# A change to a kernel

A Trainium2 kernel in Tile for eight cores. Each change is traced through the code before it is run; then its result is given, and at the end why.

## The inputs

From the reference program:

~~~python
D_MODEL = 1024
BATCH = 1
SEQ = 1024
DEPTH = 1
NSA_HEADS = 8
NSA_KV_GROUPS = 2
NSA_GROUP = NSA_HEADS // NSA_KV_GROUPS
NSA_HEAD_DIM = 64
ROPE_DIM = NSA_HEAD_DIM // 4
ROPE_THETA = 500000.0
CMP_BLOCK = 32
CMP_STRIDE = 16
CMP_HIDDEN = 256
SLC_BLOCK = 64
SLC_TOPK = 16
WINDOW = 512
Q_BLOCK = 128
RET_HEADS = 4
RET_QK_DIM = 128
RET_V_DIM = 256
RET_CHUNK = 128
RET_ROPE_THETA = 10000.0
D_FF = 2816
CONV_WIDTH = 3
EPS = 1e-6
NEG = -1e30
NSA_Q_W = NSA_HEADS * NSA_HEAD_DIM
NSA_KV_W = NSA_KV_GROUPS * NSA_HEAD_DIM
RET_QK_W = RET_HEADS * RET_QK_DIM
RET_V_W = RET_HEADS * RET_V_DIM
IN_SPLITS = (NSA_Q_W, 6 * NSA_KV_W, 3 * NSA_HEADS, RET_QK_W, RET_QK_W, RET_V_W, RET_V_W, 2 * D_MODEL)
IN_PROJ_W = sum(IN_SPLITS)
kernel_name = 'hybrid_nsa_retention_convffn'
_drawn_inputs = setup_float32
def setup_float32(seed: int = 0) -> dict:
    key = jax.random.key(0)
    ks = jax.random.split(key, 20)
    f32 = jnp.float32
    L = DEPTH
    def nrm(k, shape, fan_in):
        return jax.random.normal(k, shape, f32) * (fan_in ** -0.5)
    def gain(k, shape):
        return 1.0 + 0.02 * jax.random.normal(k, shape, f32)
    return {
        'x': jax.random.normal(ks[0], (BATCH, SEQ, D_MODEL), f32),
        'norm_mix_w': gain(ks[1], (L, D_MODEL)),
        'w_in': nrm(ks[2], (L, D_MODEL, IN_PROJ_W), D_MODEL),
        'cmp_pe_k': 0.02 * jax.random.normal(ks[3], (L, CMP_BLOCK, NSA_HEAD_DIM), f32),
        'cmp_w1_k': nrm(ks[4], (L, CMP_BLOCK * NSA_HEAD_DIM, CMP_HIDDEN), CMP_BLOCK * NSA_HEAD_DIM),
        'cmp_w2_k': nrm(ks[5], (L, CMP_HIDDEN, NSA_HEAD_DIM), CMP_HIDDEN),
        'cmp_pe_v': 0.02 * jax.random.normal(ks[6], (L, CMP_BLOCK, NSA_HEAD_DIM), f32),
        'cmp_w1_v': nrm(ks[7], (L, CMP_BLOCK * NSA_HEAD_DIM, CMP_HIDDEN), CMP_BLOCK * NSA_HEAD_DIM),
        'cmp_w2_v': nrm(ks[8], (L, CMP_HIDDEN, NSA_HEAD_DIM), CMP_HIDDEN),
        'w_nsa_branch': nrm(ks[9], (L, NSA_Q_W, D_MODEL), NSA_Q_W),
        'ret_gn_w': gain(ks[10], (L, RET_HEADS, RET_V_DIM)),
        'w_ret_branch': nrm(ks[11], (L, RET_V_W, D_MODEL), RET_V_W),
        'w_mix_out': nrm(ks[12], (L, D_MODEL, D_MODEL), D_MODEL),
        'norm_ffn_w': gain(ks[13], (L, D_MODEL)),
        'w_ffn_up': nrm(ks[14], (L, D_MODEL, 2 * D_FF), D_MODEL),
        'ffn_conv_w': nrm(ks[15], (L, CONV_WIDTH, 2 * D_FF), CONV_WIDTH),
        'ffn_conv_b': 0.01 * jax.random.normal(ks[16], (L, 2 * D_FF), f32),
        'w_ffn_down': nrm(ks[17], (L, D_FF, D_MODEL), D_FF),
        'norm_final_w': gain(ks[18], (D_MODEL,)),
    }
def setup_float32(seed=0):
    import zlib
    import numpy as np
    out = dict(_drawn_inputs(seed))
    spreads = {}
    factors = {'norm_mix_w': 3.577,
     'cmp_pe_k': 64.0,
     'cmp_pe_v': 64.0,
     'ret_gn_w': 8.0,
     'norm_ffn_w': 11.746,
     'ffn_conv_b': 24.031,
     'norm_final_w': 8.435}
    for name, (base, spread) in spreads.items():
        noise = np.random.default_rng([zlib.crc32(name.encode()), seed]).standard_normal(out[name].shape)
        drawn = base * np.exp(spread * noise) if base else spread * noise
        out[name] = jnp.asarray(drawn.astype(out[name].dtype))
    for name, factor in factors.items():
        out[name] = (out[name] * factor).astype(out[name].dtype)
    return out
def setup_inputs():
    return {k: jnp.asarray(v).astype(jnp.bfloat16) for k, v in setup_float32(0).items()}
~~~

## The kernel

This version passes the check below.

~~~python
import numpy as np
import ml_dtypes
from contextlib import ExitStack
import concourse.bass as bass
import concourse.tile as tile
from concourse import mybir
BF = mybir.dt.bfloat16
F32 = mybir.dt.float32
ACT = mybir.ActivationFunctionType
ALU = mybir.AluOpType
AX = mybir.AxisListType
NPBF = ml_dtypes.bfloat16
S = 1024
EPS = 1e-6
NEG = -1e30
FF = 352
GROUPS = [list(range(8))]
def input_shard_spec():
    q = ("core_b", "hbm")
    return {
        "cmp_w1_k": (None, None, q),
        "cmp_w1_v": (None, None, q),
        "cmp_w2_k": (None, q, None),
        "cmp_w2_v": (None, q, None),
    }
def _rope(dim, theta):
    half = dim // 2
    inv = np.power(np.float32(theta), -np.arange(half, dtype=np.float32) / half)
    ang = np.arange(S, dtype=np.float32)[:, None] * inv[None, :].astype(np.float32)
    return np.cos(ang).astype(np.float64), np.sin(ang).astype(np.float64)
def _tables():
    ident = np.eye(128)
    p = np.arange(128)
    diag = np.where(p[None, :] > p[:, None], NEG, 0.0)
    far = np.where(p[None, :] <= p[:, None], NEG, 0.0)
    swap_r = np.zeros((128, 128))
    for d in range(64):
        swap_r[d + 64, d] = -1.0
        swap_r[d, d + 64] = 1.0
    causal01 = (p[None, :] >= p[:, None]).astype(np.float64)
    t = np.arange(S)
    c = np.arange(128)
    cmp_ok = (16 * c[None, :] + 31 <= t[:, None]) & (c[None, :] < 63)
    cmp_bias = np.where(cmp_ok, 0.0, NEG)
    cmp_tc = cmp_bias[:, 0:64].reshape(8, 128, 64).transpose(1, 0, 2).reshape(128, 512)
    masks = np.concatenate([diag, diag.T, far, far.T, swap_r, causal01, cmp_tc], axis=1)
    cn, sn = _rope(16, 500000.0)
    rope_n = np.concatenate([cn, cn, -sn, sn], axis=1).reshape(8, 128, 32).transpose(1, 0, 2)
    cr, sr = _rope(128, 10000.0)
    cr = np.concatenate([cr.T, cr.T], 0)
    sr = np.concatenate([sr.T, sr.T], 0)
    ret = np.zeros((4, 4, 128, S))
    for h in range(4):
        lg = np.log1p(-np.exp2(-5.0 - h))
        qd = np.exp(lg * t)[None, :]
        kd = np.exp(-lg * t)[None, :] * (128.0 ** -0.5)
        ret[h, 0], ret[h, 1] = cr * qd, sr * qd
        ret[h, 2], ret[h, 3] = cr * kd, sr * kd
    pick = np.zeros((3, 64, S))
    for b in range(3):
        pick[b, b] = 1.0
    valid0 = (p >= 31).astype(np.float32)[:, None]
    return dict(
        ident=ident.astype(NPBF), masks=masks.astype(NPBF), cmp_ct=cmp_bias.T.astype(NPBF).copy(),
        rope_n=rope_n.astype(np.float32).copy(), ret=ret.reshape(4, 4 * 128, S).astype(NPBF),
        valid0=valid0, pick=pick.astype(NPBF),
    )
def kernel(tc, ins, outs):
    nc = tc.nc
    T = {k: nc.inline_tensor(v, name="tab_" + k) for k, v in _tables().items()}
    x = ins["x"][0]
    w_in = ins["w_in"][0].rearrange("(k p) c -> p k c", p=128)
    out = outs[0][0]
    pid = nc.sync.snap(nc.sync.partition_id())
    grp = nc.sync.snap(pid // 4)
    rh = nc.sync.snap(pid // 2)
    vpid = nc.vector.snap(nc.vector.partition_id())
    vg4 = nc.vector.snap((vpid // 4) * 4)
    vg = nc.vector.snap(vpid // 4)
    vp2 = nc.vector.snap((vpid // 2) * 2)
    mm = nc.tensor.matmul
    V, A, PE = nc.vector, nc.scalar, nc.tensor
    D = nc.sync.dma_start
    DA = nc.scalar.dma_start
    K = tc.keep_in_program_order
    def KD(**k):
        return K(D(**k))
    def KA(**k):
        return K(DA(**k))
    es = ExitStack()
    with tc.manual_schedule(engines={mybir.EngineType.PE}), es:
        W = es.enter_context(tc.sbuf_pool(name="W", bufs=1))
        psA = es.enter_context(tc.psum_pool(name="psA", bufs=4))
        psB = es.enter_context(tc.psum_pool(name="psB", bufs=1))
        psC = es.enter_context(tc.psum_pool(name="psC", bufs=2))
        psD = es.enter_context(tc.psum_pool(name="psD", bufs=1))
        def bank(shape=(128, 512), dt=F32):
            return psA.tile(list(shape), dt, name="bank", tag="bank")
        def fbank(shape=(128, 512), dt=F32):
            return psB.tile(list(shape), dt, name="fbank", tag="fbank")
        def cbank(shape=(128, 512), dt=F32):
            return psC.tile(list(shape), dt, name="cbank", tag="cbank")
        def dbank(shape=(128, 512), dt=F32):
            return psD.tile(list(shape), dt, name="dbank", tag="dbank")
        def exchange(dst, src, pat, how):
            with tc.collective(replica_groups=GROUPS, shared_outs=[dst], sems=1) as cc:
                (recv,) = cc.sems
                inc = cc.remote_dma_broadcast_einops(dst, src, remote_sem=recv, **{how: pat})
                cc.wait_inc(recv, inc, acquire=[dst])
        def allgather(dst, src):
            exchange(dst, src, "R p f -> S p R f", "repeat")
        def gather(pairs):
            with tc.collective(replica_groups=GROUPS, shared_outs=[d for d, _ in pairs], sems=len(pairs)) as cc:
                incs = [cc.remote_dma_broadcast_einops(d, s_, remote_sem=sem, repeat="R p f -> S p R f") for (d, s_), sem in zip(pairs, cc.sems)]
                for (d, _), sem, inc in zip(pairs, cc.sems, incs):
                    cc.wait_inc(sem, inc, acquire=[d])
        def wt(shape, name, dt=BF, pool=None, **k):
            return (pool or W).tile(list(shape), dt, name=name, **k)
        ident = wt([128, 128], "ident")
        msk = wt([128, 6 * 128 + 512], "msk")
        m_diag, m_diagT, m_far, m_farT, swap_r, causal01 = (msk[:, z * 128:(z + 1) * 128] for z in range(6))
        cmp_tc = msk[:, 768:1280].rearrange("p (i c) -> p i c", c=64)
        wret = wt([128, 8, 1024], "wret", tag="wret")
        wnsa = wt([128, 4, 1024], "wnsa")
        wmix = wt([128, 8, 1024], "wmix")
        orT = wt([128, 8, 128], "orT")
        hTa = wt([128, 8, 4, 128], "hTa", tag="bigA")
        hTb = wt([128, 8, 4, 128], "hTb", tag="bigB")
        xT = wt([128, 8, 128], "xT")
        ones_bf = wt([128, 128], "ones_bf")
        cvec = wt([8, FF], "cvec")
        nvec = wt([8, 128], "nvec")
        cvT = wt([128, 3, 8], "cvT", F32)
        wnf = wt([128, 8], "wnf", F32)
        V.memset(ones_bf[:], 1.0)
        cneg = wt([128, 8], "cneg", F32)
        V.memset(cneg[:], -0.5)
        epsb = wt([128, 1], "epsb", F32)
        V.memset(epsb[:], EPS)
        early, half = ExitStack(), ExitStack()
        S1 = half.enter_context(tc.sbuf_pool(name="S1", bufs=1))
        X = half.enter_context(tc.sbuf_pool(name="X", bufs=3))
        E = early.enter_context(tc.sbuf_pool(name="E", bufs=1))
        xt = wt([128, 1024], "xt", pool=E)
        wnm = wt([128, 1024], "wnm", pool=E)
        wkv = wt([128, 8, 768], "wkv", pool=E)
        wq3 = wt([128, 8, 196], "wq3", pool=E)
        tabq = wt([128, 8, 32], "tabq", F32, pool=E)
        tabk = wt([128, 1, 32], "tabk", F32, pool=E)
        wqr = wt([128, 8, 128], "wqr", pool=E)
        wkr = wt([128, 8, 128], "wkr", pool=E)
        tabr = wt([128, 4, S], "tabr", pool=E)
        wgr = wt([128, 8, 128], "wgr", pool=S1)
        wgm = wt([128, 8, 256], "wgm", pool=S1)
        w1 = wt([128, 32, 128], "w1", pool=S1)
        w2 = wt([128, 128], "w2", pool=S1)
        pe2 = wt([32, 128], "pe2", pool=S1)
        peT = wt([128, 32], "peT", pool=S1)
        gnwb = wt([128, 128], "gnwb", pool=S1)
        valid0 = wt([128, 1], "valid0", F32, pool=S1)
        cmp_ct = wt([128, S], "cmp_ct", pool=S1)
        def wslice(dst, off, n):
            KD(out=dst, in_=w_in[:, :, bass.ds(off, n)])
        KD(out=xt[:], in_=x[bass.ds(pid * 128, 128), :])
        DA(out=ident[:], in_=T["ident"][:, :])
        KD(out=wnm[:], in_=ins["norm_mix_w"][0:1, :].to_broadcast([128, 1024]))
        for k in range(0, 8, 4):
            KD(out=wkv[:, k:k + 4], in_=w_in[:, k:k + 4, 512:1280])
        KD(out=tabk[:], in_=T["rope_n"][:, bass.ds(pid, 1), :])
        ssq = wt([128, 1], "ssq", F32)
        xn = wt([128, 1024], "xn", pool=E)
        junk = wt([128, 1024], "junk", pool=E)
        A.activation(out=junk[:], in_=xt[:], func=ACT.Square, accum_out=ssq[:])
        V.tensor_scalar(out=ssq[:], in0=ssq[:], scalar1=1.0 / 1024, scalar2=EPS, op0=ALU.mult, op1=ALU.add)
        nc.gpsimd.tensor_tensor(out=ssq[:], in0=ssq[:], in1=cneg[:, 0:1], op=ALU.pow)
        V.scalar_tensor_tensor(out=xn[:], in0=xt[:], scalar=ssq[:], in1=wnm[:], op0=ALU.mult, op1=ALU.mult)
        hs = [wt([128, 4, 128], f"hs{z}", pool=E) for z in range(2)]
        for z in range(2):
            tp = bank((128, 4, 128), BF)
            for k in range(4):
                PE.transpose(tp[:, k, :], xn[:, (z * 4 + k) * 128:(z * 4 + k + 1) * 128], ident[:])
            if z:
                A.copy(out=hs[z][:], in_=tp[:])
            else:
                V.tensor_copy(out=hs[z][:], in_=tp[:])
        flat = "p r k t -> p r (k t)"
        gather([(hTa[:].rearrange(flat), hs[0][:].rearrange("p k t -> p (k t)")),
                (hTb[:].rearrange(flat), hs[1][:].rearrange("p k t -> p (k t)"))])
        def hT(k, c):
            return (hTa, hTb)[k // 4][:, c * 4:(c + 1) * 4, k % 4, :]
        def hTt(k, i):
            return (hTa, hTb)[k // 4][:, i, k % 4, :]
        V.memset(w1[:], 0.0)
        V.memset(w2[:], 0.0)
        gate = wt([1, 8], "gate")
        KD(out=gate[0:1, 0:1], in_=hTa[0:1, 7, 0, 0:1])
        wslice(wq3[:, :, 0:64], pid * 64, 64)
        wslice(wq3[:, :, 64:192], pid * 128 + 2328, 128)
        with nc.allow_non_contiguous_dma(reason="three gate columns"):
            wslice(wq3[:, :, 192:195], pid * 3 + 1280, 3)
        KD(out=tabq[:], in_=T["rope_n"][:, :, :])
        wslice(wqr[:], rh * 128 + 1304, 128)
        KD(out=pe2[:, 0:64], in_=ins["cmp_pe_k"][0])
        KD(out=pe2[:, 64:128], in_=ins["cmp_pe_v"][0])
        for n, nm in enumerate("kv"):
            o = n * 64
            KD(out=w1[o:o + 64, :, o:o + 64], in_=ins["cmp_w1_" + nm][0].rearrange("(l d) h -> d l h", d=64))
            KD(out=w2[o:o + 64, o:o + 64], in_=ins["cmp_w2_" + nm][0])
        wslice(wkr[:], rh * 128 + 1816, 128)
        KD(out=msk[:], in_=T["masks"][:, :])
        for z in range(2):
            KD(out=tabr[:, z * 2:z * 2 + 2, :], in_=T["ret"][bass.ds(rh, 1), z * 256:(z + 1) * 256, :].rearrange("o (a p) s -> p (o a) s", p=128))
        wslice(wgr[:], pid * 128 + 3352, 128)
        KD(out=cmp_ct[:], in_=T["cmp_ct"][:, :])
        KD(out=valid0[:], in_=T["valid0"][:, :])
        KD(out=gnwb[:], in_=ins["ret_gn_w"][0].rearrange("h e -> (h e)")[None, bass.ds(pid * 128, 128)].to_broadcast([128, 128]))
        wslice(wgm[:], pid * 256 + 4376, 256)
        def rope16(buf, tab, shape):
            t1 = X.tile(list(shape) + [16], F32, name="rp1", bufs=2)
            t2 = X.tile(list(shape) + [16], F32, name="rp2", bufs=2)
            V.tensor_tensor(out=t1[:], in0=buf[..., 0:16], in1=tab[0], op=ALU.mult)
            V.tensor_tensor(out=t2[..., 0:8], in0=buf[..., 8:16], in1=tab[1], op=ALU.mult)
            V.tensor_tensor(out=t2[..., 8:16], in0=buf[..., 0:8], in1=tab[2], op=ALU.mult)
            V.tensor_tensor(out=buf[..., 0:16], in0=t1[:], in1=t2[:], op=ALU.add)
        kvs = wt([128, 2, 4, 64], "kvs", pool=E)
        snd = wt([128, 2, 3, 128], "snd", pool=E)
        pk0, pk1 = bank(), bank()
        for c, p in ((0, pk0), (1, pk1)):
            for k in range(8):
                mm(p[:, 0:384], lhsT=hs[k // 4][:, k % 4, :], rhs=wkv[:, k, c * 384:(c + 1) * 384], start=(k == 0), stop=(k == 7))
        p0 = pk0[:, 0:384].rearrange("p (s g d) -> p g s d", g=2, d=64)
        p1 = pk1[:, 0:384].rearrange("p (s g d) -> p g s d", g=2, d=64)
        V.tensor_copy(out=kvs[:, :, 0, :], in_=p0[:, :, 2, :])
        V.tensor_copy(out=kvs[:, :, 1, :], in_=p1[:, :, 1, :])
        A.copy(out=kvs[:, :, 2:4, :], in_=p0[:, :, 0:2, :])
        A.copy(out=snd[:, :, 2, 0:64], in_=p1[:, :, 0, :])
        A.copy(out=snd[:, :, 2, 64:128], in_=p1[:, :, 2, :])
        for z in range(2):
            tp = bank((128, 4, 128), BF)
            for k in range(4):
                PE.transpose(tp[:, k, :], xt[:, (z * 4 + k) * 128:(z * 4 + k + 1) * 128], ident[:])
            A.copy(out=xT[:, z * 4:z * 4 + 4, :], in_=tp[:])
        tb = tabk[:].rearrange("p o (g f) -> p o g f", g=1)
        rope16(kvs[:, :, 0:2, :], [tb[..., a:b].to_broadcast([128, 2, 2, b - a]) for a, b in ((0, 16), (16, 24), (24, 32))], (128, 2, 2))
        tp = cbank((128, 2, 2, 128), BF)
        for g in range(2):
            for a in (1, 0):
                PE.transpose(tp[:, g, a, :], kvs[:, g, 2 * a:2 * a + 2, :].rearrange("p s d -> p (s d)"), ident[:])
        V.tensor_copy(out=snd[:, :, 0:2, :], in_=tp[:])
        kvall = wt([128, 8, 2, 3, 128], "kvall", pool=S1)
        allgather(kvall[:].rearrange("p r g a t -> p r (g a t)"), snd[:].rearrange("p g a t -> p (g a t)"))
        qraw = wt([128, 8, 64], "qraw", pool=S1)
        vr = wt([128, 8, 128], "vr", pool=S1)
        gt = wt([128, 8, 3], "gt", F32, pool=S1)
        for i in range(0, 8, 2):
            p = bank((128, 2, 256))
            for u in range(2):
                for k in range(8):
                    mm(p[:, u, 0:195], lhsT=hTt(k, i + u), rhs=wq3[:, k, 0:195], start=(k == 0), stop=(k == 7))
            A.copy(out=qraw[:, i:i + 2, :], in_=p[:, :, 0:64])
            V.tensor_copy(out=vr[:, i:i + 2, :], in_=p[:, :, 64:192])
            A.activation(out=gt[:, i:i + 2, :], in_=p[:, :, 192:195], func=ACT.Tanh, scale=0.5)
        rope16(qraw[:], [tabq[:, :, a:b] for a, b in ((0, 16), (16, 24), (24, 32))], (128, 8))
        qr = wt([128, S], "qr", pool=S1)
        kr = wt([128, S], "kr", pool=S1)
        def ret_rope(raw, dst, ti, cs):
            p2 = bank()
            mm(p2[:], lhsT=swap_r, rhs=raw[:], start=True, stop=True)
            t1 = X.tile([128, 512], BF, name="t1")
            t2 = X.tile([128, 512], BF, name="t2")
            V.tensor_tensor(out=t1[:], in0=p2[:], in1=tabr[:, ti + 1, cs], op=ALU.mult)
            V.tensor_tensor(out=t2[:], in0=raw[:], in1=tabr[:, ti, cs], op=ALU.mult)
            V.tensor_tensor(out=dst[:, cs], in0=t1[:], in1=t2[:], op=ALU.add)
        def ret_proj():
            pend = []
            for n, (w, dst, ti, c) in enumerate(((wqr, qr, 0, 0), (wkr, kr, 2, 0), (wqr, qr, 0, 1), (wkr, kr, 2, 1))):
                p = (fbank, dbank)[n % 2]()
                for k in range(8):
                    mm(p[:], lhsT=w[:, k, :], rhs=hT(k, c), start=(k == 0), stop=(k == 7))
                    if k == 3 and pend:
                        ret_rope(*pend.pop())
                    yield
                raw = X.tile([128, 512], BF, name="raw")
                A.copy(out=raw[:], in_=p[:])
                pend.append((raw, dst, ti, slice(c * 512, (c + 1) * 512)))
            yield
            ret_rope(*pend.pop())
            while True:
                yield
        qz = wt([128, S], "qz", pool=S1)
        qa = wt([128, S], "qa", pool=S1)
        V.memset(qz[64:128, :], 0.0)
        V.memset(qa[64:128, :], 0.0)
        for c in range(2):
            tp = cbank((64, 4, 128), BF)
            for z in range(4):
                PE.transpose(tp[:, z, :], qraw[:, c * 4 + z, :], ident[:])
            V.tensor_copy(out=qz[0:64, c * 512:(c + 1) * 512], in_=tp[:].rearrange("p a t -> p (a t)"))
            A.copy(out=qa[0:64, c * 512:(c + 1) * 512], in_=tp[:].rearrange("p a t -> p (a t)"))
        ks = wt([128, 4, 256], "ks", pool=S1)
        kw = wt([128, 4, 256], "kw", pool=S1)
        kc = wt([128, 128], "kc", pool=S1)
        cmpT = wt([128, S], "cmpT", pool=S1)
        vsw = wt([128, 8, 2, 65], "vsw", pool=S1)
        vc = wt([128, 65], "vc", pool=S1)
        V.memset(vc[:], 0.0)
        V.memset(vc[:, 64:65], 2.0)
        V.memset(vsw[:, :, :, 64:65], 2.0)
        V.memset(kc[:], 0.0)
        KD(out=ks[64:128], in_=T["pick"][1].rearrange("p (r t) -> p r t", r=4))
        KD(out=kw[64:128], in_=T["pick"][2].rearrange("p (r t) -> p r t", r=4))
        KD(out=kc[64:128, :], in_=T["pick"][0, :, 0:128])
        def pick(a, rows=slice(0, 128)):
            return kvall[rows, :, bass.ds(vg, 1), a, :].rearrange("p r g t -> p (r g) t")
        V.tensor_copy(out=cmpT[:].rearrange("p (r t) -> p r t", r=8), in_=pick(1))
        V.tensor_copy(out=ks[0:64].rearrange("p a (r t) -> p (a r) t", t=128), in_=pick(0, slice(0, 64)))
        V.tensor_copy(out=kw[0:64].rearrange("p a (r t) -> p (a r) t", t=128), in_=pick(0, slice(64, 128)))
        V.tensor_copy(out=vsw[:, :, :, 0:64], in_=pick(2).rearrange("p r (b d) -> p r b d", b=2))
        ksf = ks[:].rearrange("p r t -> p (r t)")
        kwf = kw[:].rearrange("p r t -> p (r t)")
        rp = ret_proj()
        def step(g, n=1):
            for _ in range(n):
                next(g)
        def weave_more():
            step(rp, 12)
        tp = cbank((128, 32), BF)
        PE.transpose(tp[:], pe2[:], ident[0:32, 0:32])
        V.tensor_copy(out=peT[:], in_=tp[:])
        ph = cbank((128, 64))
        for l in range(32):
            mm(ph[:, 0:63], lhsT=w1[:, l, :], rhs=cmpT[:, l:l + 62 * 16 + 1:16], start=(l == 0), stop=(l == 31), skip_group_check=True)
        for l in range(32):
            mm(ph[:, 63:64], lhsT=w1[:, l, :], rhs=peT[:, l:l + 1], start=(l == 0), stop=(l == 31), skip_group_check=True)
        hb = wt([128, 64], "hb", F32, pool=S1)
        g1 = wt([128, 64], "cg1", F32, pool=S1)
        g2 = wt([128, 64], "cg2", F32, pool=S1)
        hid = wt([128, 64], "hid", pool=S1)
        V.tensor_copy(out=g1[:], in_=ph[:])
        V.tensor_scalar(out=hb[:], in0=g1[:], scalar1=g1[:, 63:64], scalar2=None, op0=ALU.add)
        V.tensor_tensor(out=g1[:], in0=hb[:], in1=hb[:], op=ALU.mult)
        V.tensor_scalar(out=g1[:], in0=g1[:], scalar1=0.044715, scalar2=1.0, op0=ALU.mult, op1=ALU.add)
        V.tensor_tensor(out=g1[:], in0=g1[:], in1=hb[:], op=ALU.mult)
        A.activation(out=g2[:], in_=g1[:], func=ACT.Tanh, scale=0.7978845608028654)
        V.tensor_scalar(out=hb[:], in0=hb[:], scalar1=0.5, scalar2=None, op0=ALU.mult)
        V.scalar_tensor_tensor(out=hid[:], in0=g2[:], scalar=1.0, in1=hb[:], op0=ALU.add, op1=ALU.mult)
        weave_more()
        pc = cbank((128, 64))
        mm(pc[:], lhsT=w2[:], rhs=hid[:], start=True, stop=True)
        csend = wt([128, 64], "csend", F32, pool=S1)
        call = wt([128, 8, 64], "call", F32, pool=S1)
        V.tensor_copy(out=csend[:], in_=pc[:])
        allgather(call[:], csend[:])
        def loads():
            for k in range(0, 8, 2):
                KA(out=wret[:, k:k + 2], in_=ins["w_ret_branch"][0].rearrange("(k p) c -> p k c", p=128)[:, k:k + 2, :])
                yield
            for k in range(0, 4, 2):
                KA(out=wnsa[:, k:k + 2], in_=ins["w_nsa_branch"][0].rearrange("(k p) c -> p k c", p=128)[:, k:k + 2, :])
                yield
            for k in range(0, 8, 2):
                KA(out=wmix[:, k:k + 2], in_=ins["w_mix_out"][0].rearrange("(k p) c -> p k c", p=128)[:, k:k + 2, :])
                yield
            while True:
                yield
        ld = loads()
        grs = wt([128, 8, 128], "grs", pool=S1)
        gms = wt([128, 2, 8, 128], "gms", pool=S1)
        def filler():
            for h in range(2):
                p = fbank((128, 4, 128))
                for z in range(4):
                    for k in range(8):
                        mm(p[:, z, :], lhsT=hTt(k, h * 4 + z), rhs=wgr[:, k, :], start=(k == 0), stop=(k == 7))
                        if k % 4 == 3:
                            yield
                th = X.tile([128, 4, 128], BF, name="th", bufs=2)
                A.activation(out=th[:], in_=p[:], func=ACT.Tanh, scale=0.5)
                g1 = X.tile([128, 4, 128], BF, name="g1", bufs=2)
                V.scalar_tensor_tensor(out=g1[:], in0=th[:], scalar=1.0, in1=p[:], op0=ALU.add, op1=ALU.mult)
                V.tensor_tensor(out=grs[:, h * 4:h * 4 + 4, :], in0=g1[:], in1=gnwb[:].rearrange("p (o f) -> p o f", o=1).to_broadcast([128, 4, 128]), op=ALU.mult)
            for g in range(2):
                for c in range(2):
                    p = fbank()
                    for k in range(8):
                        mm(p[:], lhsT=wgm[:, k, g * 128:(g + 1) * 128], rhs=hT(k, c), start=(k == 0), stop=(k == 7))
                        yield
                    A.activation(out=gms[:, g, c * 4:c * 4 + 4, :], in_=p[:].rearrange("p (s t) -> p s t", t=128), func=ACT.Tanh, scale=0.5)
            while True:
                yield
        fl_ = [filler()]
        def fill(n=1):
            for _ in range(n):
                next(fl_[0])
        mx = wt([128, 8, 3, 2], "mx", F32, pool=S1)
        nmx = wt([128, 8, 67], "nmx", pool=S1)
        mx1 = wt([128, 8, 3], "mx1", F32, pool=S1)
        V.memset(mx[:], -3.0e38)
        V.memset(nmx[:], 0.0)
        def s1(i):
            q = qz[:, i * 128:(i + 1) * 128]
            jobs = []
            for b, key in ((1, ksf), (2, kwf)):
                blocks = list(range(0 if b == 1 else max(0, i - 4), i + 1))
                for n, a in enumerate(range(0, len(blocks), 4)):
                    bl = blocks[a:a + 4]
                    if b == 2 and len(blocks) == 5:
                        bl = blocks[0:3] if n == 0 else blocks[3:5]
                    def job(bl=bl, b=b, key=key, n=n):
                        p = bank()
                        wdt = 128 * len(bl)
                        masks = [(bi, m_diag) for bi in range(len(bl)) if bl[bi] == i]
                        if b == 2 and i - 4 in bl:
                            masks.append((bl.index(i - 4), m_far))
                        mm(p[:, 0:wdt], lhsT=q, rhs=key[:, bl[0] * 128:bl[0] * 128 + wdt], start=True, stop=not masks)
                        for z, (bi, m_) in enumerate(masks):
                            mm(p[:, bi * 128:(bi + 1) * 128], lhsT=ident[:], rhs=m_, start=False, stop=(z == len(masks) - 1))
                        V.reduce_max(out=mx[:, i, b, n:n + 1], in_=p[:, 0:wdt], axis=AX.X)
                    jobs.append(job)
            return jobs
        def s1c(i):
            q = qz[:, i * 128:(i + 1) * 128]
            p = cbank((128, 64))
            mm(p[:], lhsT=q, rhs=kc[:, 0:64], start=True, stop=False)
            mm(p[:], lhsT=ident[:], rhs=cmp_tc[:, i, :], start=False, stop=True)
            V.reduce_max(out=mx[:, i, 0, 0:1], in_=p[:], axis=AX.X)
        def put_max(h0):
            V.tensor_reduce(out=mx1[:, h0:h0 + 4, :], in_=mx[:, h0:h0 + 4], axis=AX.X, op=ALU.max)
            V.tensor_scalar(out=nmx[:, h0:h0 + 4, 64:67], in0=mx1[:, h0:h0 + 4, :], scalar1=-1.0, scalar2=None, op0=ALU.mult)
            p = cbank((67, 512))
            for z in range(4):
                mm(p[:, z * 128:(z + 1) * 128], lhsT=nmx[:, h0 + z, :], rhs=ident[:], start=True, stop=True)
            V.tensor_copy(out=qa[64:67, h0 * 128:h0 * 128 + 512], in_=p[64:67, :])
        def s2(c):
            jobs = []
            for j in range(8):
                for b, key, P in ((1, ksf, Ps), (2, kwf, Pw)):
                    lo = max(c * 512, j * 128)
                    hi = min((c + 1) * 512, S if b == 1 else j * 128 + 640)
                    if lo >= hi:
                        continue
                    def job(b=b, key=key, P=P, j=j, lo=lo, hi=hi):
                        p = bank()
                        masks = []
                        if lo == j * 128:
                            masks.append((0, m_diagT))
                        if b == 2 and (j + 4) * 128 >= lo and (j + 5) * 128 <= hi:
                            masks.append(((j + 4) * 128 - lo, m_farT))
                        mm(p[:, 0:hi - lo], lhsT=key[:, j * 128:(j + 1) * 128], rhs=qa[:, lo:hi], start=True, stop=not masks)
                        for z, (o, m_) in enumerate(masks):
                            mm(p[:, o:o + 128], lhsT=ident[:], rhs=m_, start=False, stop=(z == len(masks) - 1))
                        A.activation(out=P[j][:, lo - j * 128:hi - j * 128], in_=p[:, 0:hi - lo], func=ACT.Exp, scale=0.125)
                    jobs.append(job)
            def jobc():
                p = bank()
                mm(p[:], lhsT=kc[:], rhs=qa[:, c * 512:(c + 1) * 512], start=True, stop=False)
                mm(p[:], lhsT=ident[:], rhs=cmp_ct[:, c * 512:(c + 1) * 512], start=False, stop=True)
                A.activation(out=Pc[:, c * 512:(c + 1) * 512], in_=p[:], func=ACT.Exp, scale=0.125)
            jobs.append(jobc)
            return jobs
        oas = wt([128, 8, 64], "oas", pool=S1)
        rec = wt([128, 8, 3], "rec", F32, pool=S1)
        coef = wt([128, 8, 3], "coef", F32, pool=S1)
        def pv(i):
            p = cbank((128, 3, 65))
            for b, P, lo in ((1, Ps, 0), (2, Pw, max(0, i - 4))):
                for j in range(lo, i + 1):
                    mm(p[:, b, :], lhsT=P[j][:, (i - j) * 128:(i - j + 1) * 128], rhs=vsw[:, j, b - 1, :], start=(j == lo), stop=(j == i))
            mm(p[:, 0, :], lhsT=Pc[:, i * 128:(i + 1) * 128], rhs=vc[:], start=True, stop=True)
            V.reciprocal(out=rec[:, i, :], in_=p[:, :, 64])
            V.scalar_tensor_tensor(out=coef[:, i, :], in0=gt[:, i, :], scalar=1.0, in1=rec[:, i, :], op0=ALU.add, op1=ALU.mult)
            if i == 0:
                V.tensor_tensor(out=coef[:, 0, 0:1], in0=coef[:, 0, 0:1], in1=valid0[:], op=ALU.mult)
            oa = X.tile([128, 64], F32, name="oa")
            V.tensor_scalar(out=oa[:], in0=p[:, 0, 0:64], scalar1=coef[:, i, 0:1], scalar2=None, op0=ALU.mult)
            V.scalar_tensor_tensor(out=oa[:], in0=p[:, 1, 0:64], scalar=coef[:, i, 1:2], in1=oa[:], op0=ALU.mult, op1=ALU.add)
            V.scalar_tensor_tensor(out=oas[:, i, :], in0=p[:, 2, 0:64], scalar=coef[:, i, 2:3], in1=oa[:], op0=ALU.mult, op1=ALU.add)
        oret = wt([128, 8, 128], "oret", F32, pool=S1)
        st6 = wt([128, 8, 6], "st6", F32, pool=S1)
        stats = wt([128, 8, 2], "stats", F32, pool=S1)
        state = dbank((128, 128))
        scs, krts, sbfs = {}, {}, {}
        def retention():
            for n in range(9):
                if n < 8:
                    ns = slice(n * 128, (n + 1) * 128)
                    p = bank((128, 128))
                    mm(p[:], lhsT=kr[:, ns], rhs=qr[:, ns], start=True, stop=True)
                    scs[n] = X.tile([128, 128], BF, name="sc")
                    V.tensor_tensor(out=scs[n][:], in0=p[:], in1=causal01, op=ALU.mult)
                    if n < 7:
                        pk = cbank((128, 128), BF)
                        PE.transpose(pk[:], kr[:, ns], ident[:])
                        krts[n] = X.tile([128, 128], BF, name="krt")
                        A.copy(out=krts[n][:], in_=pk[:])
                yield
                if n:
                    m = n - 1
                    ms = slice(m * 128, (m + 1) * 128)
                    po = bank((128, 128))
                    mm(po[:], lhsT=scs[m][:], rhs=vr[:, m, :], start=True, stop=(m == 0))
                    if m < 7:
                        mm(state[:], lhsT=krts[m][:], rhs=vr[:, m, :], start=(m == 0), stop=(m == 6), skip_group_check=True)
                    if m:
                        mm(po[:], lhsT=qr[:, ms], rhs=sbfs[m][:], start=False, stop=True)
                    if m < 7:
                        sbfs[m + 1] = X.tile([128, 128], BF, name="sbf")
                        A.copy(out=sbfs[m + 1][:], in_=state[:])
                    yield
                    V.bn_stats(out=st6[:, m, :], in_=po[:])
                    A.copy(out=oret[:, m, :], in_=po[:])
                    V.bn_aggr(out=stats[:, m, :], in_=st6[:, m, :])
            while True:
                yield
        jobs = [j for i in range(8) for j in s1(i)]
        for z, job in enumerate(jobs):
            job()
            step(rp, 1 if z < 22 else 2)
        step(rp, 4)
        early.close()
        L = half.enter_context(tc.sbuf_pool(name="L", bufs=1, reuse_waits="tile"))
        Ps = [wt([128, S - 128 * j], f"Ps{j}", pool=L) for j in range(8)]
        Pw = [wt([128, min(640, S - 128 * j)], f"Pw{j}", pool=L) for j in range(8)]
        Pc = wt([128, S], "Pc", pool=L)
        cs_ = wt([128, 64], "cs_", pool=S1)
        with nc.allow_low_precision(reason="bf16 operand of the next matmul"):
            V.tensor_reduce(out=cs_[:], in_=call[:, bass.ds(vg4, 4), :].rearrange("p r c -> p c r"), axis=AX.X, op=ALU.add)
        V.tensor_copy(out=kc[0:64, 0:63], in_=cs_[0:64, 0:63])
        tp = cbank((64, 128), BF)
        PE.transpose(tp[:], cs_[:], ident[:])
        V.tensor_copy(out=vc[0:63, 0:64], in_=tp[0:63, 64:128])
        for i in range(8):
            s1c(i)
            fill(1)
            if i == 3:
                put_max(0)
        put_max(4)
        rt = retention()
        jobs = s2(0) + s2(1)
        for z, job in enumerate(jobs):
            job()
            step(rt, 1)
            if z % 3 == 2:
                next(ld)
        step(rt, 20)
        stall = wt([128, 8, 16], "stall", F32, pool=S1)
        allgather(stall[:], stats[:].rearrange("p a b -> p (a b)"))
        for i in range(8):
            pv(i)
            fill(3)
            next(ld)
        oax = wt([128, 8, 64], "oax")
        exchange(oax[:], oas[:], "R p S f -> S p R f", "rearrange")
        mean = wt([128, 8], "mean", F32, pool=S1)
        var = wt([128, 8], "var", F32, pool=S1)
        dif = wt([128, 8], "dif", F32, pool=S1)
        st2 = wt([128, 2, 8, 2], "st2", F32, pool=S1)
        V.tensor_copy(out=st2[:].rearrange("p r a b -> p r (a b)"), in_=stall[:, bass.ds(vp2, 2), :])
        V.tensor_tensor(out=mean[:], in0=st2[:, 0, :, 0], in1=st2[:, 1, :, 0], op=ALU.add)
        V.tensor_scalar(out=mean[:], in0=mean[:], scalar1=0.5, scalar2=None, op0=ALU.mult)
        V.tensor_tensor(out=dif[:], in0=st2[:, 0, :, 0], in1=st2[:, 1, :, 0], op=ALU.subtract)
        V.tensor_tensor(out=dif[:], in0=dif[:], in1=dif[:], op=ALU.mult)
        V.tensor_tensor(out=var[:], in0=st2[:, 0, :, 1], in1=st2[:, 1, :, 1], op=ALU.add)
        V.tensor_scalar(out=var[:], in0=var[:], scalar1=0.5, scalar2=EPS, op0=ALU.mult, op1=ALU.add)
        V.scalar_tensor_tensor(out=var[:], in0=dif[:], scalar=0.25, in1=var[:], op0=ALU.mult, op1=ALU.add)
        nc.gpsimd.tensor_tensor(out=var[:], in0=var[:], in1=cneg[:], op=ALU.pow)
        V.tensor_scalar(out=var[:], in0=var[:], scalar1=0.5, scalar2=None, op0=ALU.mult)
        ors = wt([128, 8, 128], "ors", pool=L)
        fill(16)
        for i in range(8):
            on = X.tile([128, 128], BF, name="on")
            V.tensor_scalar(out=on[:], in0=oret[:, i, :], scalar1=mean[:, i:i + 1], scalar2=var[:, i:i + 1], op0=ALU.subtract, op1=ALU.mult)
            V.tensor_tensor(out=ors[:, i, :], in0=on[:], in1=grs[:, i, :], op=ALU.mult)
        orx = wt([128, 8, 128], "orx")
        exchange(orx[:], ors[:], "R p S f -> S p R f", "rearrange")
        fill(60)
        gm = wt([128, 8, 2, 128], "gm")
        exchange(gm[:], gms[:], "R p g S f -> S p R g f", "rearrange")
        gmf = gm[:].rearrange("p r g t -> p (r g) t")
        for _ in range(12):
            next(ld)
        oaT = wt([128, 4, 128], "oaT")
        tp = cbank((128, 4, 128), BF)
        oaf = oax[:].rearrange("p r f -> p (r f)")
        for k in range(4):
            PE.transpose(tp[:, k, :], oaf[:, k * 128:(k + 1) * 128], ident[:])
        V.tensor_copy(out=oaT[:], in_=tp[:])
        for z in range(2):
            tp = cbank((128, 4, 128), BF)
            for k in range(4):
                PE.transpose(tp[:, k, :], orx[:, z * 4 + k, :], ident[:])
            V.tensor_copy(out=orT[:, z * 4:z * 4 + 4, :], in_=tp[:])
        pas, pbs = [], []
        for z in range(2):
            pa = bank((128, 4, 128))
            for c in range(4):
                c0 = (z * 4 + c) * 128
                for k in range(4):
                    mm(pa[:, c, :], lhsT=wnsa[:, k, c0:c0 + 128], rhs=oaT[:, k, :], start=(k == 0), stop=(k == 3))
            pas.append(pa)
        for z in range(2):
            pb = bank((128, 4, 128))
            for c in range(4):
                c0 = (z * 4 + c) * 128
                for k in range(8):
                    mm(pb[:, c, :], lhsT=wret[:, k, c0:c0 + 128], rhs=orT[:, k, :], start=(k == 0), stop=(k == 7))
            pbs.append(pb)
        half.close()
        S2 = es.enter_context(tc.sbuf_pool(name="S2", bufs=1, reuse_waits="tile"))
        X = es.enter_context(tc.sbuf_pool(name="X2", bufs=3, reuse_waits="tile"))
        wup = wt([128, 8, 2, FF], "wup", pool=S2)
        up_src = ins["w_ffn_up"][0].rearrange("(k p) (g c) -> p k g c", p=128, g=2)
        for k in range(0, 8, 4):
            for g in range(2):
                KD(out=wup[:, k:k + 4, g], in_=up_src[:, k:k + 4, g, bass.ds(pid * FF, FF)])
        KD(out=cvec[0:6, :], in_=ins["ffn_conv_w"][0].rearrange("j (g c) -> (j g) c", g=2)[:, bass.ds(pid * FF, FF)])
        KD(out=cvec[6:8, :], in_=ins["ffn_conv_b"][0].rearrange("(g c) -> g c", g=2)[:, bass.ds(pid * FF, FF)])
        KD(out=nvec[:], in_=ins["norm_ffn_w"][0].rearrange("(k p) -> k p", p=128))
        wfin = wt([128, 1024], "wfin", pool=S2)
        wdn = [wt([128, 8, 1024], f"wdn{j}", pool=S2) for j in range(3)]
        dn_src = ins["w_ffn_down"][0].rearrange("(r q) c -> q r c", q=FF)
        def load_down(j):
            n = min(128, FF - j * 128)
            for r in range(0, 8, 2):
                KD(out=wdn[j][0:n, r:r + 2, :], in_=dn_src[j * 128:j * 128 + n, r:r + 2, :])
        load_down(0)
        tp = cbank((128, 4, 8), BF)
        for a in range(3):
            n = min(128, FF - a * 128)
            PE.transpose(tp[0:n, a, :], cvec[:, a * 128:a * 128 + n], ident[0:8, 0:8])
        PE.transpose(tp[:, 3, :], nvec[:], ident[0:8, 0:8])
        V.tensor_copy(out=cvT[:, 0:2], in_=tp[:, 0:2])
        V.tensor_copy(out=cvT[0:96, 2], in_=tp[0:96, 2])
        V.tensor_copy(out=wnf[:], in_=tp[:, 3])
        mT = wt([128, 8, 128], "mT", pool=S2)
        for z in range(2):
            ma = X.tile([128, 4, 128], F32, name="ma", bufs=2)
            mb = X.tile([128, 4, 128], F32, name="mb", bufs=2)
            V.scalar_tensor_tensor(out=ma[:], in0=gmf[:, z * 4:z * 4 + 4, :], scalar=1.0, in1=pas[z][:], op0=ALU.add, op1=ALU.mult)
            V.scalar_tensor_tensor(out=mb[:], in0=gmf[:, 8 + z * 4:12 + z * 4, :], scalar=1.0, in1=pbs[z][:], op0=ALU.add, op1=ALU.mult)
            V.tensor_tensor(out=mT[:, z * 4:z * 4 + 4, :], in0=ma[:], in1=mb[:], op=ALU.add)
        x1 = wt([128, 8, 128], "x1", pool=S2)
        x1w = wt([128, 8, 128], "x1w", pool=S2)
        x1all = [wt([128, 8, 4, 128], f"x1all{z}", tag=("bigA", "bigB")[z]) for z in range(2)]
        pss = dbank((128, 128))
        sqs = []
        def add_sq(z):
            for c in range(2):
                k = z * 2 + c
                mm(pss[:], lhsT=ones_bf[:], rhs=sqs[z][:, c, :], start=(k == 0), stop=(k == 7), skip_group_check=True)
        pairs = []
        for z in range(4):
            p = bank((128, 2, 128))
            for c in range(2):
                c0 = (z * 2 + c) * 128
                for k in range(8):
                    mm(p[:, c, :], lhsT=wmix[:, k, c0:c0 + 128], rhs=mT[:, k, :], start=(k == 0), stop=(k == 7))
            x1f = X.tile([128, 2, 128], F32, name="x1f", bufs=2)
            x1q = X.tile([128, 2, 128], BF, name="x1q", bufs=4)
            V.scalar_tensor_tensor(out=x1f[:], in0=p[:], scalar=0.5, in1=xT[:, z * 2:z * 2 + 2, :], op0=ALU.mult, op1=ALU.add)
            for c in range(2):
                V.tensor_scalar(out=x1w[:, z * 2 + c, :], in0=x1f[:, c, :], scalar1=wnf[:, z * 2 + c:z * 2 + c + 1], scalar2=None, op0=ALU.mult)
            A.activation(out=x1q[:], in_=x1f[:], func=ACT.Square)
            A.copy(out=x1[:, z * 2:z * 2 + 2, :], in_=x1f[:])
            sqs.append(x1q)
            if z:
                add_sq(z - 1)
            pairs.append((x1all[z // 2][:, :, (z % 2) * 2:(z % 2) * 2 + 2, :].rearrange("p r k t -> p r (k t)"), x1w[:, z * 2:z * 2 + 2, :].rearrange("p k t -> p (k t)")))
        add_sq(3)
        rs = wt([128, 128], "rs", F32, pool=S2)
        rsall = wt([128, 8, 128], "rsall", F32, pool=S2)
        V.tensor_scalar(out=rs[:], in0=pss[:], scalar1=1.0 / 1024, scalar2=EPS, op0=ALU.mult, op1=ALU.add)
        V.reciprocal(out=rs[:], in_=rs[:])
        A.activation(out=rs[:], in_=rs[:], func=ACT.Sqrt)
        gather(pairs + [(rsall[:], rs[:])])
        KD(out=gate[0:1, 1:2], in_=x1all[1][0:1, 7, 0, 0:1])
        load_down(1)
        load_down(2)
        KD(out=wfin[:], in_=ins["norm_final_w"][None, :].to_broadcast([128, 1024]))
        act = [wt([128, 8, 128], f"act{j}", pool=S2) for j in range(3)]
        actx = [wt([128, 8, 128], f"actx{j}", pool=S2) for j in range(3)]
        for j in range(3):
            n = min(128, FF - j * 128)
            cvs = []
            for g in range(2):
                u = X.tile([128, 1026], BF, name="u", bufs=2)
                V.memset(u[:, 0:2], 0.0)
                pp = [bank(), bank()]
                for z in range(2):
                    if j == 0:
                        for k in range(z * 4, z * 4 + 4):
                            for c in range(2):
                                mm(pp[c][0:n], lhsT=wup[:, k, g, j * 128:j * 128 + n], rhs=x1all[k // 4][:, c * 4:c * 4 + 4, k % 4, :], start=(k == 0), stop=(k == 7))
                    else:
                        c = z
                        for k in range(8):
                            mm(pp[c][0:n], lhsT=wup[:, k, g, j * 128:j * 128 + n], rhs=x1all[k // 4][:, c * 4:c * 4 + 4, k % 4, :], start=(k == 0), stop=(k == 7))
                for c in range(2):
                    V.tensor_tensor(out=u[0:n, 2 + c * 512:514 + c * 512], in0=pp[c][0:n], in1=rsall[0:n, c * 4:c * 4 + 4, :].rearrange("p r t -> p (r t)"), op=ALU.mult)
                t = X.tile([128, S], F32, name="t", bufs=2)
                A.activation(out=t[0:n], in_=u[0:n, 2:1026], func=ACT.Identity, scale=cvT[0:n, j, 4 + g:5 + g], bias=cvT[0:n, j, 6 + g:7 + g])
                V.scalar_tensor_tensor(out=t[0:n], in0=u[0:n, 1:1025], scalar=cvT[0:n, j, 2 + g:3 + g], in1=t[0:n], op0=ALU.mult, op1=ALU.add)
                V.scalar_tensor_tensor(out=t[0:n], in0=u[0:n, 0:1024], scalar=cvT[0:n, j, g:g + 1], in1=t[0:n], op0=ALU.mult, op1=ALU.add)
                cvs.append(t)
            sg = X.tile([128, S], BF, name="sg", bufs=1)
            A.activation(out=sg[0:n], in_=cvs[0][0:n], func=ACT.Silu)
            V.tensor_tensor(out=act[j][0:n].rearrange("p r t -> p (r t)"), in0=sg[0:n], in1=cvs[1][0:n], op=ALU.mult)
            exchange(actx[j][0:n], act[j][0:n], "R p S f -> S p R f", "rearrange")
        po = [fbank(), dbank()]
        for n in range(2):
            for k in range(4):
                mm(po[n][:, k * 128:(k + 1) * 128], lhsT=x1[:, n * 4 + k, :], rhs=ident[:], start=(k == 0), stop=False, skip_group_check=True)
        for j in range(3):
            m = min(128, FF - j * 128)
            for r in range(8):
                for n in range(2):
                    mm(po[n][:], lhsT=actx[j][0:m, r, :], rhs=wdn[j][0:m, r, n * 512:(n + 1) * 512], start=False, stop=(j == 2 and r == 7), skip_group_check=True)
        fs = wt([128, 2], "fs", F32, pool=S2)
        fr = wt([128, 1], "fr", F32, pool=S2)
        fo = wt([128, 1024], "fo", pool=S2)
        fall = wt([128, 8, 1024], "fall", tag="wret")
        for n in range(2):
            junk2 = X.tile([128, 512], BF, name="junk2", bufs=1)
            A.activation(out=junk2[:], in_=po[n][:], func=ACT.Square, accum_out=fs[:, n:n + 1])
        V.tensor_tensor(out=fr[:], in0=fs[:, 0:1], in1=fs[:, 1:2], op=ALU.add)
        V.tensor_scalar(out=fr[:], in0=fr[:], scalar1=1.0 / 1024, scalar2=EPS, op0=ALU.mult, op1=ALU.add)
        nc.gpsimd.tensor_tensor(out=fr[:], in0=fr[:], in1=cneg[:, 0:1], op=ALU.pow)
        for n in range(2):
            V.scalar_tensor_tensor(out=fo[:, n * 512:(n + 1) * 512], in0=po[n][:], scalar=fr[:], in1=wfin[:, n * 512:(n + 1) * 512], op0=ALU.mult, op1=ALU.mult)
        allgather(fall[:], fo[:])
        D(out=out.rearrange("(r p) f -> p r f", p=128), in_=fall[:])
~~~

## The check

Each version is built for the chip and then run in the instruction-level simulator with its race detector on. The run must end, and the outputs must be finite and agree with the reference within bounds. A version can fail by a data race, a semaphore race, a deadlock, NaN or inf, wrong values, a read of memory that it has not written, or a refusal by the build. The simulator fills memory that was never written with NaN and refuses most reads of bytes that still belong to an earlier tile. Tile gives a tile its slot at its first write; tiles of one tag take their slots in the order in which the code first writes them, while other ready work may be reordered; a deadlock over slots is found when the kernel is built.

## Change 1, to the kernel above

~~~diff
--- before.py
+++ after.py
@@ -4,6 +4,8 @@
 import concourse.bass as bass
 import concourse.tile as tile
 from concourse import mybir
+from concourse.kernels.custom_comms.operand import get_peer_info
+from concourse.libnrt import ArmIdentity
 BF = mybir.dt.bfloat16
 F32 = mybir.dt.float32
 ACT = mybir.ActivationFunctionType
@@ -65,6 +67,11 @@
         rope_n=rope_n.astype(np.float32).copy(), ret=ret.reshape(4, 4 * 128, S).astype(NPBF),
         valid0=valid0, pick=pick.astype(NPBF),
     )
+def _peer(arm, rank):
+    want = arm.logical - arm.logical % 8 + rank
+    node = arm.node_id_4
+    dst = next(a for a in (ArmIdentity(node * 128 + k, n=256) for k in range(128)) if a.logical == want)
+    return get_peer_info(arm.pa, dst.pa), get_peer_info(dst.pa, arm.pa)
 def kernel(tc, ins, outs):
     nc = tc.nc
     T = {k: nc.inline_tensor(v, name="tab_" + k) for k, v in _tables().items()}
@@ -167,6 +174,10 @@
         for k in range(0, 8, 4):
             KD(out=wkv[:, k:k + 4], in_=w_in[:, k:k + 4, 512:1280])
         KD(out=tabk[:], in_=T["rope_n"][:, bass.ds(pid, 1), :])
+        wslice(wq3[:, :, 0:64], pid * 64, 64)
+        wslice(wq3[:, :, 64:192], pid * 128 + 2328, 128)
+        with nc.allow_non_contiguous_dma(reason="three gate columns"):
+            wslice(wq3[:, :, 192:195], pid * 3 + 1280, 3)
         ssq = wt([128, 1], "ssq", F32)
         xn = wt([128, 1024], "xn", pool=E)
         junk = wt([128, 1024], "junk", pool=E)
@@ -194,27 +205,24 @@
         V.memset(w2[:], 0.0)
         gate = wt([1, 8], "gate")
         KD(out=gate[0:1, 0:1], in_=hTa[0:1, 7, 0, 0:1])
-        wslice(wq3[:, :, 0:64], pid * 64, 64)
-        wslice(wq3[:, :, 64:192], pid * 128 + 2328, 128)
-        with nc.allow_non_contiguous_dma(reason="three gate columns"):
-            wslice(wq3[:, :, 192:195], pid * 3 + 1280, 3)
         KD(out=tabq[:], in_=T["rope_n"][:, :, :])
         wslice(wqr[:], rh * 128 + 1304, 128)
+        KD(out=gate[0:1, 2:3], in_=hTb[0:1, 7, 0, 0:1])
         KD(out=pe2[:, 0:64], in_=ins["cmp_pe_k"][0])
         KD(out=pe2[:, 64:128], in_=ins["cmp_pe_v"][0])
         for n, nm in enumerate("kv"):
             o = n * 64
             KD(out=w1[o:o + 64, :, o:o + 64], in_=ins["cmp_w1_" + nm][0].rearrange("(l d) h -> d l h", d=64))
             KD(out=w2[o:o + 64, o:o + 64], in_=ins["cmp_w2_" + nm][0])
+        KD(out=msk[:], in_=T["masks"][:, :])
         wslice(wkr[:], rh * 128 + 1816, 128)
-        KD(out=msk[:], in_=T["masks"][:, :])
         for z in range(2):
             KD(out=tabr[:, z * 2:z * 2 + 2, :], in_=T["ret"][bass.ds(rh, 1), z * 256:(z + 1) * 256, :].rearrange("o (a p) s -> p (o a) s", p=128))
         wslice(wgr[:], pid * 128 + 3352, 128)
+        wslice(wgm[:], pid * 256 + 4376, 256)
+        KD(out=gnwb[:], in_=ins["ret_gn_w"][0].rearrange("h e -> (h e)")[None, bass.ds(pid * 128, 128)].to_broadcast([128, 128]))
         KD(out=cmp_ct[:], in_=T["cmp_ct"][:, :])
         KD(out=valid0[:], in_=T["valid0"][:, :])
-        KD(out=gnwb[:], in_=ins["ret_gn_w"][0].rearrange("h e -> (h e)")[None, bass.ds(pid * 128, 128)].to_broadcast([128, 128]))
-        wslice(wgm[:], pid * 256 + 4376, 256)
         def rope16(buf, tab, shape):
             t1 = X.tile(list(shape) + [16], F32, name="rp1", bufs=2)
             t2 = X.tile(list(shape) + [16], F32, name="rp2", bufs=2)
@@ -381,7 +389,7 @@
                 V.tensor_tensor(out=grs[:, h * 4:h * 4 + 4, :], in0=g1[:], in1=gnwb[:].rearrange("p (o f) -> p o f", o=1).to_broadcast([128, 4, 128]), op=ALU.mult)
             for g in range(2):
                 for c in range(2):
-                    p = fbank()
+                    p = (fbank, dbank)[c]()
                     for k in range(8):
                         mm(p[:], lhsT=wgm[:, k, g * 128:(g + 1) * 128], rhs=hT(k, c), start=(k == 0), stop=(k == 7))
                         yield
@@ -492,7 +500,7 @@
                         pk = cbank((128, 128), BF)
                         PE.transpose(pk[:], kr[:, ns], ident[:])
                         krts[n] = X.tile([128, 128], BF, name="krt")
-                        A.copy(out=krts[n][:], in_=pk[:])
+                        V.tensor_copy(out=krts[n][:], in_=pk[:])
                 yield
                 if n:
                     m = n - 1
@@ -505,7 +513,7 @@
                         mm(po[:], lhsT=qr[:, ms], rhs=sbfs[m][:], start=False, stop=True)
                     if m < 7:
                         sbfs[m + 1] = X.tile([128, 128], BF, name="sbf")
-                        A.copy(out=sbfs[m + 1][:], in_=state[:])
+                        V.tensor_copy(out=sbfs[m + 1][:], in_=state[:])
                     yield
                     V.bn_stats(out=st6[:, m, :], in_=po[:])
                     A.copy(out=oret[:, m, :], in_=po[:])
@@ -516,6 +524,8 @@
         for z, job in enumerate(jobs):
             job()
             step(rp, 1 if z < 22 else 2)
+            if z >= 6:
+                fill(1)
         step(rp, 4)
         early.close()
         L = half.enter_context(tc.sbuf_pool(name="L", bufs=1, reuse_waits="tile"))
@@ -547,7 +557,7 @@
         allgather(stall[:], stats[:].rearrange("p a b -> p (a b)"))
         for i in range(8):
             pv(i)
-            fill(3)
+            fill(2)
             next(ld)
         oax = wt([128, 8, 64], "oax")
         exchange(oax[:], oas[:], "R p S f -> S p R f", "rearrange")
@@ -623,7 +633,6 @@
             n = min(128, FF - j * 128)
             for r in range(0, 8, 2):
                 KD(out=wdn[j][0:n, r:r + 2, :], in_=dn_src[j * 128:j * 128 + n, r:r + 2, :])
-        load_down(0)
         tp = cbank((128, 4, 8), BF)
         for a in range(3):
             n = min(128, FF - a * 128)
@@ -674,6 +683,7 @@
         A.activation(out=rs[:], in_=rs[:], func=ACT.Sqrt)
         gather(pairs + [(rsall[:], rs[:])])
         KD(out=gate[0:1, 1:2], in_=x1all[1][0:1, 7, 0, 0:1])
+        load_down(0)
         load_down(1)
         load_down(2)
         KD(out=wfin[:], in_=ins["norm_final_w"][None, :].to_broadcast([128, 1024]))
@@ -727,5 +737,13 @@
         nc.gpsimd.tensor_tensor(out=fr[:], in0=fr[:], in1=cneg[:, 0:1], op=ALU.pow)
         for n in range(2):
             V.scalar_tensor_tensor(out=fo[:, n * 512:(n + 1) * 512], in0=po[n][:], scalar=fr[:], in1=wfin[:, n * 512:(n + 1) * 512], op0=ALU.mult, op1=ALU.mult)
-        allgather(fall[:], fo[:])
+        with tc.collective(replica_groups=GROUPS, shared_outs=[fall[:]], sems=1) as cc:
+            (recv,) = cc.sems
+            for arm in tc.SwitchCoreId([mybir.EngineType.Pool], n=256):
+                rank = arm.logical % 8
+                to, _ = _peer(arm, 0)
+                cc.remote_dma(fall[:, rank, :], fo[:], remote_sem=recv, pid=to.peer_pid, routing_id=to.peer_routing_id, dma_engine_mask=to.peer_dma_mask)
+                if rank == 0:
+                    total = sum(bin(_peer(arm, r)[1].peer_dma_mask).count("1") for r in range(8))
+                    cc.wait_inc(recv, total, acquire=[fall[:]])
         D(out=out.rearrange("(r p) f -> p r f", p=128), in_=fall[:])
~~~

### Trace

1. The hunks, in order.
- Imports and `_peer`: host-side names, with no device buffer.
- `wq3` loads (three `wslice`) move ahead of the first gather; the removed block is the same three lines.
- A new DMA writes `gate[0:1, 2:3]` from `hTb`. The loads of `msk`, `wkr`, `wgm`, `gnwb`, `cmp_ct`, `valid0` change order.
- `filler`: `p = fbank()` becomes `p = (fbank, dbank)[c]()`, touching pools psB and psD, one slot each.
- `retention`: two copies out of PSUM (`krts`, `sbfs`) go from A to V.
- The s1 loop gains `if z >= 6: fill(1)`.
- `pv` loop: `fill(3)` becomes `fill(2)`.
- `load_down(0)` moves behind the x1 gather, after the `gate[0:1, 1:2]` DMA.
- The last allgather becomes a per-core `remote_dma` of `fo` to rank 0, with `wait_inc` only under `rank == 0`.

2. `wq3` loads. `wq3` is an E tile created before the moved lines, and the source is `w_in`, an input. The first reader is `mm(p[:, u, 0:195], ... rhs=wq3[:, k, 0:195])`, much later. The columns written are 0:64, 64:192 and 192:195, exactly those read. The move only starts the loads earlier, and Tile orders the read behind them.

3. The new gate DMA. `gate` is `[1, 8]`; columns 0, 1 and 2 are written once each and nothing reads them. The source `hTb[0:1, 7, 0, 0:1]` is filled by the gather, which has `acquire=[d]` for `hTb`. Both sides are BF, so a plain copy on the sync queue needs no cast. The reordered loads keep their destinations and sources. `msk` still precedes its first reader, `swap_r` in `ret_rope`.

4. Copies moved to V. `pk` is a BF PSUM tile read by V into a BF SBUF tile, and `state` is F32 read by V into BF. Each has one tensor input from PSUM and an SBUF output. The PSUM page lets VectorE read any dtype at an element-aligned address, so the operands are legal. The read of `state` between accumulating matmuls was there before on A; that page says hardware allows a synchronised read in the middle of a group, and Tile supplies the synchronisation.

5. The s1 loop. Does `fill` now run while `ret_proj` still owns a bank that `filler` wants? `ret_proj` takes `p = (fbank, dbank)[n % 2]()` with n = 0..3, so n = 0 and n = 2 use fbank, n = 1 and n = 3 use dbank. psB is `bufs=1`, with one tag, "fbank". Each n makes eight yields, one per matmul. Steps 1-8 are n=0, 9-16 are n=1, 17-24 are n=2, 25-32 are n=3; step 33 copies the last raw, step 34 does its rope.

6. Counting steps. `weave_more()` is called once and makes 12 steps: n=0 complete, n=1 through k=3. Number of s1 jobs: branch 1 gives 1 for i=0..3 and 2 for i=4..7, that is 12; branch 2 gives 1 for i=0..3 and 2 for the five-block lists at i=4..7, that is 12. So z runs 0..23.
- z=0: step 13, n=1 k=4.
- z=3: step 16, n=1 k=7.
- z=4: step 17. A copies the n=1 bank out, then `fbank()` is made for n=2 and its k=0 matmul is the first write, which takes the only psB slot.
- z=5: step 18, n=2 k=1.
- z=6: step 19, n=2 k=2; then `fill(1)`.

7. The first fill. It is the first call of `filler`, so it starts at `p = fbank((128, 4, 128))` and issues `mm(p[:, z, :], lhsT=hTt(k, h * 4 + z), rhs=wgr[:, k, :], ...)` for k=0..3 before it yields. That first write needs the psB slot. The slot belongs to the n=2 tile, whose accesses still to come are matmuls k=3..7 (steps 20-24, z=7..11) and `A.copy(out=raw[:], in_=p[:])` at step 25, z=12.

8. Can the remaining n=2 matmuls run ahead of the blocked filler matmul? Both are TensorE instructions, and the body stands in `tc.manual_schedule(engines={mybir.EngineType.PE})`, which leaves PE in the order written. The TensorE page adds that MATMULs keep program order; only weight loads are pulled ahead. So the filler matmul waits for the release of the n=2 tile, the release waits for the copy at step 25, the copy waits for k=7, and k=3..7 stand behind the filler matmul on PE. The cycle closes. A second slot would break it, but psB has one.

9. Does the dbank line add another? Filler yields: h=0 and h=1 give 8 each (4 z, two per z), so 16; then g=0 c=0 is fills 17-24 and g=0 c=1, now dbank, is fills 25-32. Fills before retention: 18 from z=6..23, and 8 beside `s1c`, total 26. So the filler's dbank tile has had k=0 and k=1 and is unfinished. The earlier dbank owner, n=3, is done by then, because 12 + 22 + 4 + 4 = 42 steps pass 34.

10. Then `retention` runs with `step(rt, 1)` per s2 job and no `fill` between. Its second trip part does `mm(state[:], ..., start=(m == 0), ...)`, the first write of `state`, a dbank tile. `state = dbank((128, 128))` was called earlier, but the slot comes at the first write. psD is `bufs=1`, held by the filler tile whose k=2..7 come only with the `pv` loop's `fill(2)`. PE order puts those behind the state matmul: a second, independent cycle of the same kind.

11. The fewer fills: after 26, `pv` gives 16, then `fill(16)` and `fill(60)` follow, against 16 + 32 = 48 yields in all. The count suffices, so `gms` is complete before its exchange.

12. `load_down(0)`. `wdn[0]` is read only in the `actx` matmuls, after the loads in program text. The move changes time, not content.

13. The last collective. `fall[:, rank, :]` is `[128, 1024]` and matches `fo`; the tag "wret" slot is reused after the `wret` matmuls. On ranks other than 0 no wait on `recv` appears, yet every core still runs the final `D` from `fall`. The lines that define `SwitchCoreId`, `shared_outs` and the engine masks are not printed, and the Trainium skill does not say how they behave, so this place stays open. A read of `fall` without that wait can only matter after a build that succeeds.

14. Weighing. Steps 7 and 8 give a wait cycle over the single fbank slot that no schedule avoids, because both sides are on PE in written order; step 10 gives another over dbank. Slot deadlocks are found at build, ahead of any simulated race or value. The forecast is a deadlock, met first at z=6 of the s1 loop. The final collective ranks behind it as a possibility only.

Verdict before the run: it deadlocks (chance of passing: 3 in 100).

### Result

The version deadlocked.

~~~text
concourse.bass_interp.DeadlockException: Deadlock detected!
Tile fbank_564 (needed by I-565, InstMatmult from kernel.py::382) is waiting for a slot of tag 'fbank' (without tag= or offset=, a tile's tag is its name) of pool 'psB' (bufs=1); all of that tag's slots are held by fbank_552.
If the tiles on a line above must be live at the same time, raise bufs= for their tag or give some of them another tag.
Core 0, ins I-566, InstMatmult from kernel.py::382 deadlocked waiting for instruction I-565, InstMatmult from kernel.py::382 to start in instruction I-566
Core 0, ins I-567, InstMatmult from kernel.py::382 deadlocked waiting for instruction I-566, InstMatmult from kernel.py::382 to start in instruction I-567
Core 0, ins I-570, InstMatmult from kernel.py::423 deadlocked waiting for instruction I-568, InstMatmult from kernel.py::382 to start in instruction I-570
Core 0, ins I-571, InstMatmult from kernel.py::425 deadlocked waiting for instruction I-570, InstMatmult from kernel.py::423 to start in instruction I-571
Core 0, ins I-572, InstTensorReduce from kernel.py::426 deadlocked waiting for instruction I-571, InstMatmult from kernel.py::425 to complete in instruction I-572
Core 0, ins I-572, InstTensorReduce from kernel.py::426 deadlocked waiting for instruction I-570, InstMatmult from kernel.py::423 to complete in instruction I-572
Core 0, ins I-573, InstMatmult from kernel.py::287 deadlocked waiting for instruction I-571, InstMatmult from kernel.py::425 to start in instruction I-573
Core 0, ins I-575, InstMatmult from kernel.py::276 deadlocked waiting for instruction I-570, InstMatmult from kernel.py::423 to start in instruction I-575
Core 0, ins I-575, InstMatmult from kernel.py::276 deadlocked waiting for instruction I-573, InstMatmult from concourse/ke
~~~

## Trying a fix

Steps 7 and 8 found this fault. fbank_564 with I-565 is the first filler tile and matmul, line 382; fbank_552 is the n=2 tile of ret_proj. I-573, line 287, is its k=3 matmul, queued behind I-571. Step 10 found the dbank twin, hidden here.

~~~diff
--- before.py
+++ after.py
@@ -525,5 +525,5 @@
             job()
             step(rp, 1 if z < 22 else 2)
-            if z >= 6:
+            if z >= 12:
                 fill(1)
         step(rp, 4)
~~~

At z=12 step 25 issues the copy of n=2 before the first fill, so psB can release. Fills before retention fall to 12 + 8 = 20, inside the fbank tile of g=0 c=0; the first dbank fill, number 25, comes in the pv loop after state is finished. With pv and fill(16) there are 52 fills against 48 yields. The final collective is the remaining risk: only rank 0 receives fall, yet every core reads it. Chance of passing: 77 in 100.

The patched version read memory that it had not written, or went out of bounds.

~~~text
concourse.bass_interp.WorkerFailure: Worker process crashed during simulation: 2 (exit code 1), 5 (exit code 1), 6 (exit code 1), 8 (exit code 1)
Worker 2 raised RuntimeError: Attempt to read data for sbuf tensor fall_1829 (id: 213) accessed memory that's potentially conflicting with
- wret_117 (line 125, id: 8)
(The other workers' errors are in this exception's `raised`, and on stderr.)
~~~

### A second try, on top of the first

The run shows the first fault gone: the build ends, and a second fault that it hid appears. Worker 2 reads fall_1829 where bytes may still be those of wret_117; both carry tag "wret". Workers 5, 6 and 8 crashed too, their errors not printed. The last collective of the change sends every `fo` to `_peer(arm, 0)`, so only rank 0 has `fall` filled. The closing `D(... in_=fall[:])` stands after the join and runs on all eight cores. There `wait_inc` settles only order; the join's padding puts no data in seven cores. A repair must fill all eight slices on each core that reads them. Moving `D` into the rank 0 arm would leave seven outputs unwritten, which the kernel before filled, so the faulty lines give way to the `allgather`.

~~~diff
--- before.py
+++ after.py
@@ -738,12 +738,4 @@
         for n in range(2):
             V.scalar_tensor_tensor(out=fo[:, n * 512:(n + 1) * 512], in0=po[n][:], scalar=fr[:], in1=wfin[:, n * 512:(n + 1) * 512], op0=ALU.mult, op1=ALU.mult)
-        with tc.collective(replica_groups=GROUPS, shared_outs=[fall[:]], sems=1) as cc:
-            (recv,) = cc.sems
-            for arm in tc.SwitchCoreId([mybir.EngineType.Pool], n=256):
-                rank = arm.logical % 8
-                to, _ = _peer(arm, 0)
-                cc.remote_dma(fall[:, rank, :], fo[:], remote_sem=recv, pid=to.peer_pid, routing_id=to.peer_routing_id, dma_engine_mask=to.peer_dma_mask)
-                if rank == 0:
-                    total = sum(bin(_peer(arm, r)[1].peer_dma_mask).count("1") for r in range(8))
-                    cc.wait_inc(recv, total, acquire=[fall[:]])
+        allgather(fall[:], fo[:])
         D(out=out.rearrange("(r p) f -> p r f", p=128), in_=fall[:])
~~~

Each core's `fo` now reaches slice `rank` of `fall` on all eight cores, and `acquire=[dst]` holds the final `D` until its own core has received the full count. This form passed before the change and adds no tile. The moved loads, V copies and earlier fills stay. What remains is a value or race fault in those, which a run cut short by the crash could have hidden; step counts leave little room for one. Chance of passing: 93 in 100.

The patched version passed the check.

The run confirms that the two patches together pass; it was not made on a chip. Both faults are cured, the second by giving up the send to rank 0 alone, and `_peer` and its imports stay unused. The first patch gives up six early fills. No run shows that the seven other outputs are needed: keeping the send and limiting the closing `D` to rank 0 is another place to mend. The psD cycle was never run.

## Why change 1 failed

A PSUM slot passes on only after the last use of the tile that holds it, and the body's `manual_schedule` for PE keeps every matmul where the code writes it. Where a matmul is the first write of a tile of a one-slot tag, every matmul of the tile that holds the slot must therefore stand earlier in program text.

In the kernel before the change that held: `filler` began only beside `s1c`, after `ret_proj` had made all 42 steps.

The runs showed a second fault with its own rule: a count orders a read but delivers nothing. After the join a reader of `fall` on any core waits for the largest announced total, and the join pads the count on the cores whose arm announced less, so that wait ends. Yet a core that nobody sends to still has the earlier tile's bytes in the shared slot. Before the change `allgather` pushed every `fo` to all eight cores, so each core's `D` read what had been sent to it.

On a chip. The build stops while the instructions are being ordered, so no program exists and nothing reaches a chip.

The trace in hindsight. Steps 6 to 8 decided the first result, and they hold. Steps 9 and 10 recount the same for psD: 16 + 8 fills before the filler's dbank tile, 26 before `retention`, two of its eight matmuls issued. No run reached that cycle; the patched version, with 20 fills there, does not have it. Step 13 left the last collective open and looked at the missing wait. The join supplies that wait on every core. What was missing was the data. The first patch's run fits that: its message names the bytes of `wret`, though it does not print which rank worker 2 is.

To carry over. When a generator that issues matmuls is woven into an earlier loop, count its steps against the other generator's and check that no matmul first-writes a tile of a PSUM tag whose slots are all held by tiles that still have matmuls to come in fixed PE order. With one slot, a single unfinished tile is enough. When a collective is narrowed to one receiver, check that no other core still reads its destination.
